# A change to a kernel

A Trainium2 kernel in Tile. Each change is traced through the code before it is run; then its result is given, and at the end why.

## The inputs

From the reference program:

~~~python
D_MODEL = 1024
BATCH = 1
SEQ = 256
DEPTH = 2
HEAD_DIM = 64
A_HEADS = 6
A_KV_HEADS = 2
B_HEADS = 6
C_HEADS = 4
C_KV_HEADS = 2
MIX_WIDTH = HEAD_DIM * (A_HEADS + B_HEADS + C_HEADS)
PROJ_WIDTHS = (A_HEADS * HEAD_DIM, A_KV_HEADS * HEAD_DIM, A_KV_HEADS * HEAD_DIM,
               B_HEADS * HEAD_DIM, B_HEADS * HEAD_DIM, B_HEADS * HEAD_DIM,
               C_HEADS * HEAD_DIM, C_KV_HEADS * HEAD_DIM, C_KV_HEADS * HEAD_DIM)
PROJ_WIDTH = sum(PROJ_WIDTHS)
ROPE_THETA = 10000.0
GRID_W = 64
Q_BLOCK = 128
DILATED_PATTERNS = ((128, 1), (512, 4), (2048, 16))
LOCAL_HALF_WINDOW = 128
LOCAL_BLOCK = 128
PEER_HEADS = 8
N_KEYS = 128
N_EXPERTS = N_KEYS * N_KEYS
PEER_TOPK = 16
PEER_DK = 128
PEER_CHUNK = 128
NORM_EPS = 1e-6
NEG_INF = -1e30
ATTN_SCALE = HEAD_DIM ** -0.5
kernel_name = "hybrid_parallel_heads_peer_encoder"
_drawn_inputs = setup_inputs
def setup_inputs(seed: int = 0) -> dict:
    key = jax.random.key(seed)
    ks = jax.random.split(key, 12)
    f32 = jnp.float32
    nrm = lambda k, shape: jax.random.normal(k, shape, dtype=f32)
    return {
        "x": nrm(ks[0], (BATCH, SEQ, D_MODEL)),
        "attn_norm": 1.0 + 0.02 * nrm(ks[1], (DEPTH, D_MODEL)),
        "w_in": nrm(ks[2], (DEPTH, D_MODEL, PROJ_WIDTH)) * D_MODEL ** -0.5,
        "qk_gain": 1.0 + 0.02 * nrm(ks[3], (DEPTH, 3, 2, HEAD_DIM)),
        "sink_logits": 0.5 * nrm(ks[4], (DEPTH, C_HEADS)),
        "out_norm": 1.0 + 0.02 * nrm(ks[5], (DEPTH, MIX_WIDTH)),
        "w_out": nrm(ks[6], (DEPTH, MIX_WIDTH, D_MODEL)) * MIX_WIDTH ** -0.5,
        "ffn_norm": 1.0 + 0.02 * nrm(ks[7], (DEPTH, D_MODEL)),
        "peer_wq": nrm(ks[8], (DEPTH, D_MODEL, PEER_HEADS * PEER_DK)) * D_MODEL ** -0.5,
        "peer_keys": nrm(ks[9], (DEPTH, PEER_HEADS, 2, N_KEYS, PEER_DK // 2)) * (PEER_DK // 2) ** -0.5,
        "peer_u": nrm(ks[10], (DEPTH, N_EXPERTS, D_MODEL)) * D_MODEL ** -0.5,
        "peer_v": nrm(ks[11], (DEPTH, N_EXPERTS, D_MODEL)) * PEER_HEADS ** -0.5,
    }
def setup_inputs(seed=0):
    import zlib
    import numpy as np
    out = dict(_drawn_inputs(seed))
    spreads = {}
    factors = {'sink_logits': 8.0}
    for name, (base, spread) in spreads.items():
        noise = np.random.default_rng([zlib.crc32(name.encode()), seed]).standard_normal(out[name].shape)
        drawn = base * np.exp(spread * noise) if base else spread * noise
        out[name] = __import__('jax').numpy.asarray(drawn.astype(out[name].dtype))
    for name, factor in factors.items():
        out[name] = (out[name] * factor).astype(out[name].dtype)
    return out
~~~

## The kernel

This version passes the check below. Parts that the changes do not touch are left out, as marked.

~~~python
import math
from contextlib import ExitStack
import concourse.bass as bass
import concourse.tile as tile
from concourse import mybir
from concourse._compat import with_exitstack
F32 = mybir.dt.float32
I32 = mybir.dt.int32
BF = mybir.dt.bfloat16
U32 = mybir.dt.uint32
AF = mybir.ActivationFunctionType
OP = mybir.AluOpType
AX = mybir.AxisListType
# ... lines 14 to 19 stand in the diff
NK = 640
C_ID = 0
C_IO = 128
C_BB = 144
# ... lines 24 to 33 stand in the diff
    wp = ctx.enter_context(tc.tile_pool(name="wp", bufs=N8))
    t4 = ctx.enter_context(tc.tile_pool(name="t4", bufs=N4))
    sp = ctx.enter_context(tc.tile_pool(name="sp", bufs=2))
    pp = ctx.enter_context(tc.tile_pool(name="pp", bufs=4, space=PSUM))
    pa = ctx.enter_context(tc.tile_pool(name="pa", bufs=1, space=PSUM))
    def big(name):
        return t4.tile([128, 1024], F32, tag="t4", name=name)
    def slab(name):
        return wp.tile([128, 2048], F32, tag="w8", name=name)
    def bank(tag, name):
        return pa.tile([128, 512], F32, tag=tag, name=name)
    def ps(name):
        return pp.tile([128, 512], F32, tag="ps", name=name)
    X = cp.tile([128, 2, 1024], F32, name="X")
    CON = cp.tile([128, C_END - C_BB], F32, name="CON")
    CI = cp.tile([128, C_BB], F32, name="CI")
    ident = CI[:, C_ID:C_ID + 128]
    iota = CI[:, C_IO:C_IO + 16]
    biasB = CON[:, 0:512].rearrange("p (b k) -> p b k", b=2)
    biasC = CON[:, 512:1024].rearrange("p (b k) -> p b k", b=2)
# ... lines 54 to 60 stand in the diff
    FG = cp.tile([128, 1024], F32, name="FG")
    GA = cp.tile([128, 24], F32, name="GA")
    SK = cp.tile([128, 4], F32, name="SK")
# ... lines 64 to 73 stand in the diff
            return WKV[l][2].rearrange("p (k c) -> p k c", k=8)[:, k, :]
        i = (0 if c0 == 0 else 3) + k // 4
        return WKV[l][i].rearrange("p (k c) -> p k c", k=4)[:, k % 4, :]
    def w_qi(l, k, c):
        return WQI[l][2 * c + k // 4].rearrange("p (k c) -> p k c", k=4)[:, k % 4, :]
    def w_o(l, m, z):
        return WO[l][m // 2].rearrange("p (m c) -> p m c", m=2)[:, m % 2, z * 512:(z + 1) * 512]
    def w_q(l, k, h):
        return WQ[l][h // 2].rearrange("p (k c) -> p k c", k=8)[:, k, (h % 2) * 128:(h % 2) * 128 + 128]
    QG = {}
    def load_small(l):
        if l:
            nc.sync.dma_start(GA, gains[l])
        g = QG[l] = big(f"qkg{l}")
        nc.sync.dma_start(g[:, :768], qkg[l].partition_broadcast(128))
    def load_late(l):
        nc.sync.dma_start(KEYS, keys[l])
        nc.sync.dma_start(SK, sinks[l].partition_broadcast(128))
        nc.sync.dma_start(FG, ffn_gain[l].partition_broadcast(128))
    def rope_tables(l):
        gv = QG[l][:, :768].rearrange("p (w s d) -> p w s d", w=2, s=6)
        for b in range(2):
# ... lines 96 to 122 stand in the diff
        sq = big(f"{name}_sq")
        ss = sp.tile([128, 2], F32, tag="ss", name=f"{name}_ss")
# ... lines 125 to 138 stand in the diff
    RH = {}
    def norm_h(l, b):
# ... lines 141 to 147 stand in the diff
        RH[l, b] = rms_of(X[:, b, :], f"h{l}{b}", f"rh{b}")
    def qk_rope(raw, h0, nh, groups, b, name):
        cs = slice(h0 * 64, (h0 + nh) * 64)
        rawv = raw[:, cs].rearrange("p (h d) -> p h d", d=64)
        t1 = big(f"{name}_t1")
        t2 = big(f"{name}_t2")
        a1 = t1[:, :nh * 64].rearrange("p (h d) -> p h d", d=64)
        a2 = t2[:, :nh * 64].rearrange("p (h d) -> p h d", d=64)
# ... lines 156 to 171 stand in the diff
            for c in range(q):
# ... lines 173 to 191 stand in the diff
            if c0 == 0:
                nc.scalar.activation(raw[:, :512], p, AF.Copy, scale=r)
                yield
                yield from qk_rope(raw, 0, 8, ((0, 2, 1), (2, 6, 3)), b, f"kr{l}{b}")
            elif c0 == 512:
                nc.scalar.activation(raw[:, 512:640], p[:, :128], AF.Copy, scale=r)
                nc.scalar.activation(V[:, b, :128], p[:, 128:256], AF.Copy, scale=r)
                yield
                yield from qk_rope(raw, 8, 2, ((0, 2, 5),), b, f"ks{l}{b}")
            else:
                nc.scalar.activation(V[:, b, 128:], p, AF.Copy, scale=r)
            yield
# ... lines 204 to 210 stand in the diff
    def proj_q(l, b):
        raw = QRAW[l, b] = big(f"qraw{l}{b}")
# ... lines 213 to 219 stand in the diff
                yield
    def rope_q(l, b):
# ... lines 222 to 227 stand in the diff
        yield
    def pair_info(p):
        if p < 3:
            return 0, [(p + 3 * s, s) for s in range(2)]
        if p < 6:
            return 1, [(2 * (p - 3) + s, 2 + 2 * (p - 3) + s) for s in range(2)]
        return 2, [(p - 6 + 2 * s, 8 + s) for s in range(2)]
    KTILE = [0, 0, 0, 1, 2, 3, 4, 4]
    H2, H2T = {}, {}
    GROUPS = ((0, 3), (3, 6), (6, 8))
    RF = {}
    def attn(l, b, filler=None):
        idle = filler is not None
        mix = [(bank(f"acc{z}", f"mix{l}{b}{z}") if idle else ps(f"mix{l}{b}{z}")).rearrange("p (m q) -> p m q", m=4)
               for z in range(2)]
        mT = big(f"mT{l}{b}").rearrange("p (m q) -> p m q", m=8)
        sq = big(f"msq{l}{b}").rearrange("p (m q) -> p m q", m=8)
        SC, PR, PTT, SM = {}, {}, {}, {}
        def scores(g):
            SC[g] = [ps(f"sc{l}{b}{g}{s}") for s in range(2)]
# ... lines 248 to 254 stand in the diff
            m = sp.tile([128, 4], F32, tag="am", name=f"m{l}{b}{g}")
            nm = sp.tile([128, 4], F32, tag="anm", name=f"nm{l}{b}{g}")
            ls = sp.tile([128, 4], F32, tag="als", name=f"l{l}{b}{g}")
            src = {}
            for i in range(2):
                kind, _ = pair_info(2 * g + i)
                for s in range(2):
# ... lines 262 to 294 stand in the diff
            PT = big(f"PT{l}{b}{g}").rearrange("p (t j q) -> p t j q", t=2, j=4)
# ... lines 296 to 302 stand in the diff
            hds = []
            for i in range(2):
                kind, hd = pair_info(2 * g + i)
                hds += [(h % 2, 3 * kind + h // 2, vh, 2 * i + s) for s, (h, vh) in enumerate(hd)]
            lo = [a for a in hds if a[0] == 0]
            hi = [a for a in hds if a[0] == 1]
# ... lines 309 to 315 stand in the diff
        def leave(g):
            m0, m1 = GROUPS[g]
            for a, e in ((m0, min(m1, 4)), (max(m0, 4), m1)):
# ... lines 319 to 325 stand in the diff
        def project(g):
            m0, m1 = GROUPS[g]
            if idle and g == 0:
                pw = pa.tile([128, 1024], F32, tag="hm", name=f"wo{l}{b}{g}")
                pz = [pw[:, 0:512], pw[:, 512:1024]]
            else:
                pz = [ps(f"wo{l}{b}{g}{z}") for z in range(2)]
# ... lines 333 to 354 stand in the diff
                steps(filler, n)
        scores(0)
        yield
        softmax(0)
        yield
        scores(1)
        yield
        softmax(1)
        yield
        divide(0)
        wait(4)
        yield
        if idle:
            keys_t(l, 1, 4, 5)
        values(0)
        scores(2)
        yield
        divide(1)
        softmax(2)
        yield
        pv(0)
        values(1)
        scores(3)
        yield
        divide(2)
# ... lines 380 to 386 stand in the diff
        divide(3)
        yield
        yield from project(0)
        pv(2)
        values(3)
        yield
        leave(1)
        yield
        p1 = project(1)
        next(p1)
        yield
        pv(3)
        yield
        leave(2)
        yield
        yield from p1
        yield from project(2)
# ... lines 404 to 410 stand in the diff
        yield
        RF[l, b] = rms_of(X[:, b, :], f"f{l}{b}", f"rf{b}")
        yield
    def mixer_in(l, b):
# ... lines 415 to 421 stand in the diff
        BEST[l, b] = sp.tile([128, 8, 16], F32, tag="best", name=f"best{l}{b}")
        EF[l, b] = sp.tile([128, 128], F32, tag="ef", name=f"ef{l}{b}", bufs=1)
# ... lines 424 to 442 stand in the diff
        pq = ps(f"rq{nm}")
# ... lines 444 to 450 stand in the diff
        nc.scalar.activation(q2[:, :n * 128], pq[:, :n * 128], AF.Copy)
        yield
        sS = sp.tile([128, 2, 256], F32, tag="sS", name=f"sS{nm}", bufs=1)
# ... lines 454 to 460 stand in the diff
        yield
        val = sp.tile([128, 2, 2, 16], F32, tag="rval", name=f"rv{nm}")[:, :, :n]
        idx = sp.tile([128, 2, 2, 16], U32, tag="ridx", name=f"ri{nm}")[:, :, :n]
        scr = sp.tile([128, 2, 128], F32, tag="rscr", name=f"rscr{nm}", bufs=1)
        pos = sp.tile([128, 2, 16], U32, tag="rpos", name=f"rpos{nm}")[:, :n]
        FX = {}
        for hh in range(n):
            yield from top16(*[(val[:, p, hh, :], idx[:, p, hh, :], sS[:, p, hh * 128:(hh + 1) * 128], scr[:, p, :])
                               for p in range(2)])
            FX[hh] = sp.tile([128, 2, 16, 16], BF, tag="fx", name=f"fx{nm}{hh}")
            for p in range(2):
# ... lines 472 to 481 stand in the diff
            yield from top16((BEST[l, b][:, h0 + hh, :], pos[:, hh, :], c, scr[:, 0, :112]))
        ia = sp.tile([128, 2, 16], I32, tag="ia", name=f"ia{nm}")[:, :n]
# ... lines 484 to 513 stand in the diff
        yield
# ... lines 515 to 526 stand in the diff
    ROW, ACC = {}, {}
    def fetch(l, b, s):
# ... lines 529 to 534 stand in the diff
    def weigh(l, b, s):
        a = ACT[l, b]
        nc.scalar.activation(a[:, s:s + 2], DOT[l, b][:, s:s + 2], AF.Gelu)
        gate = GATE[l, b].rearrange("p h k -> p (h k)")
        for i in range(s, s + 2):
            nc.scalar.activation(a[:, i:i + 1], a[:, i:i + 1], AF.Copy, scale=gate[:, i:i + 1])
        for i in range(s, s + 2):
            d = DG[l, b, i] = sp.tile([128, 128], F32, tag="dg", name=f"dg{l}{b}{i}", bufs=6)
            nc.scalar.activation(d, ident, AF.Copy, scale=a[:, i:i + 1])
    def gather_up(l, b, s):
        for i in range(s, s + 2):
            for h in range(2):
                nc.tensor.matmul(ACC[l, b][h], DG[l, b, i], ROW[l, b, i][:, 1024 + h * 512:1536 + h * 512],
                                 start=(i == 0), stop=(i == 127), skip_group_check=True)
# ... lines 549 to 555 stand in the diff
        DOT[l, b] = sp.tile([128, 128], F32, tag="dot", name=f"dot{l}{b}")
        ACT[l, b] = sp.tile([128, 128], F32, tag="act", name=f"act{l}{b}")
        mixer_in(l, b)
    uv_rows = (uv0, uv1)
    def run(*gens):
        gens = list(gens)
        while gens:
            for g in list(gens):
                if next(g, 0) == 0:
                    gens.remove(g)
    def chain(*gens):
        for g in gens:
            for _ in g:
                yield 1
    def once(f, *a):
        f(*a)
        yield 1
    def steps(gen, n):
        for _ in range(n):
            if next(gen, 0) == 0:
                return
    def rest(gen):
        for _ in gen:
            pass
    HEADS = ((0, 1), (1, 1), (2, 2), (4, 2), (6, 2))
# ... lines 581 to 587 stand in the diff
    load_small(0)
    load(wkv, WKV, 0, "wkv", (3, 4))
# ... lines 590 to 620 stand in the diff
                steps(rq, 1)
# ... lines 622 to 644 stand in the diff
                    rq = chain(*[route(l, 1, *h) for h in HEADS])
                if b == 1 and s == 16 and l + 1 < L:
                    load_small(l + 1)
                    load(wkv, WKV, l + 1, "wkv", range(5))
# ... lines 649 to 656 stand in the diff
                open_block(l, 1)
        rest(bg)
        settle(l, 1)
def _constants():
    import numpy as np
    p = np.arange(128)
    con = np.zeros((128, C_END), np.float32)
    con[:, C_ID:C_ID + 128] = np.eye(128, dtype=np.float32)
    con[:, C_IO:C_IO + 16] = np.arange(16)
    k = np.arange(256)
    bB = np.zeros((128, 2, 256), np.float32)
    bC = np.zeros((128, 2, 256), np.float32)
    tab = np.zeros((128, 2, 4, 64), np.float32)
    e = np.arange(64)
    f64 = (10000.0 ** (-np.arange(0, 64, 2) / 64.0)).astype(np.float32)
    f32 = (10000.0 ** (-np.arange(0, 32, 2) / 32.0)).astype(np.float32)
    for b in range(2):
        q = (p + 128 * b)[:, None]
        d = np.abs(q - k[None, :])
        cnt = np.zeros((128, 256))
        for w, r in ((128, 1), (512, 4), (2048, 16)):
            half = w // (2 * r)
            cnt += (d % r == 0) & (d // r <= half)
        bB[:, b] = np.where(cnt > 0, np.log(np.maximum(cnt, 1)), -1e30)
        bC[:, b] = np.where(d <= 128, 0.0, -1e30)
        pos = (p + 128 * b).astype(np.float32)[:, None]
        row, col = np.floor(pos / 64), pos % 64
        angA = np.where(e[None, :] < 32, row, col).astype(np.float32) * f32[e % 16][None, :]
        ang1 = pos * f64[e % 32][None, :]
        sgA = np.where(e % 32 < 16, -1.0, 1.0)
        sg1 = np.where(e < 32, -1.0, 1.0)
        tab[:, b, 0] = np.cos(angA.astype(np.float64))
        tab[:, b, 1] = np.sin(angA.astype(np.float64)) * sgA
        tab[:, b, 2] = np.cos(ang1.astype(np.float64))
        tab[:, b, 3] = np.sin(ang1.astype(np.float64)) * sg1
    con[:, C_BB:C_BB + 512] = bB.reshape(128, 512)
    con[:, C_BC:C_BC + 512] = bC.reshape(128, 512)
    con[:, C_TAB:C_TAB + 512] = tab.reshape(128, 512)
    return con
def kernel(x, attn_norm, w_in, qk_gain, sink_logits, out_norm, w_out, ffn_norm, peer_wq, peer_keys,
           peer_u, peer_v):
    import numpy as np
    import concourse.bacc as _bacc
    from concourse.bass_utils import run_bass_kernel_spmd as _run
    A = [np.asarray(t) for t in (x, attn_norm, w_in, qk_gain, sink_logits, out_norm, w_out, ffn_norm,
                                 peer_wq, peer_keys, peer_u, peer_v)]
    x, attn_norm, w_in, qk_gain, sink_logits, out_norm, w_out, ffn_norm, peer_wq, peer_keys, peer_u, peer_v = A
    L = w_in.shape[0]
    b = np.cumsum([0, 384, 128, 128, 384, 384, 384, 256, 128, 128])
    qa, ka, va, qb, kb, vb, qc, kc, vc = [w_in[:, :, b[i]:b[i + 1]] for i in range(9)]
    def heads(t, order):
        s = t.reshape(L, 1024, -1, 64)[:, :, order]
# ... lines 709 to 712 left out
    wkv = np.concatenate([ka, kb, kc, va, vb, vc], axis=2)
    wkv = np.concatenate([slabs(wkv[:, :, :512], 512, 4), slabs(wkv[:, :, 512:768], 256, 8),
                          slabs(wkv[:, :, 768:], 512, 4)], axis=1)
    wqi = slabs(np.concatenate([heads(qa, [0, 3, 1, 4, 2, 5]), qb, heads(qc, [0, 2, 1, 3])], axis=2), 512, 4)
    uv = [np.concatenate([peer_u[l], peer_v[l]], axis=1) for l in range(2)]
    keys = peer_keys.transpose(0, 2, 4, 1, 3).reshape(L, 128, 8, 128)
    gains = np.concatenate([attn_norm.reshape(L, 8, 128).transpose(0, 2, 1),
                            out_norm.reshape(L, 8, 128).transpose(0, 2, 1),
                            ffn_norm.reshape(L, 8, 128).transpose(0, 2, 1)], axis=2)
# ... lines 722 to 724 left out
    gs = np.concatenate([g[:, 0:2][:, :, swA], g[:, 2:][:, :, sw1]], axis=1)
    qkg = np.concatenate([g, gs], axis=1).reshape(L, 768)
    arrays = {
        "x": x.reshape(256, 1024), "wkv": wkv, "wqi": wqi, "w_out": slabs(w_out, 1024, 2),
# ... lines 729 to 732 left out
    feeds, args = {}, []
    for name, a in arrays.items():
        a = np.ascontiguousarray(a)
        feeds[f"in_{name}_dram"] = a
        args.append(nc.dram_tensor(f"in_{name}_dram", a.shape, mybir.dt.from_np(a.dtype), kind="ExternalInput").ap())
    args.append(nc.dram_tensor("out_0_dram", (256, 1024), F32, kind="ExternalOutput").ap())
    with tile.TileContext(nc) as tc:
        tile_trunk(tc, *args)
    r = _run(nc, [feeds], core_ids=[0])
    return r.results[0]["out_0_dram"].reshape(1, 256, 1024)
~~~

## The check

Each version is built for the chip and then run in the instruction-level simulator with its race detector on. The run must end, and the outputs must be finite and agree with the reference within bounds. A version can fail by a data race, a semaphore race, a deadlock, NaN or inf, wrong values, a read of memory that it has not written, or a refusal by the build. The simulator fills memory that was never written with NaN and refuses most reads of bytes that still belong to an earlier tile. Tile gives a tile its slot at its first write; tiles of one tag take their slots in the order in which the code first writes them, while other ready work may be reordered; a deadlock over slots is found when the kernel is built.

## Change 1, to the kernel above

~~~diff
--- before.py
+++ after.py
@@ -14,6 +14,8 @@
 PSUM = bass.MemoryType.PSUM
 NEG = -3.0e38
 N8 = 15
+DVE_SHARE = 1.15
+PE_SHARE = 0.72
 N4 = 9
 EPS = 1e-6
 NKV = 1280
@@ -24,10 +26,26 @@
 C_BC = 656
 C_TAB = 1168
 C_END = 1680
+class Meter:
+    def __init__(self, engine, base, column):
+        self.engine, self.base, self.column, self.spent = engine, base, column, 0.0
+    def __getattr__(self, name):
+        f = getattr(self.engine, name)
+        def issue(*args, **kw):
+            n = 0
+            for a in (*args, *kw.values()):
+                shape = getattr(a, "shape", None)
+                if shape is not None:
+                    n = max(n, math.prod(shape[1:]))
+            self.spent += self.base + self.column * n
+            return f(*args, **kw)
+        return issue
 @with_exitstack
 def tile_trunk(ctx: ExitStack, tc: tile.TileContext, x, wkv, wq_in, w_out, wq, keys, uv0, uv1,
                cons, qkg, sinks, gains, ffn_gain, out):
     nc = tc.nc
+    dve = Meter(nc.vector, 0.09, 1 / 960)
+    pe = Meter(nc.tensor, 0.0, 4 / 2400)
     L = wkv.shape[0]
     ctx.enter_context(tc.manual_schedule())
     cp = ctx.enter_context(tc.tile_pool(name="cp", bufs=1))
@@ -54,7 +72,7 @@
     tab = CON[:, 1024:1536].rearrange("p (b t d) -> p b t d", b=2, t=4)
     iox = cp.tile([128, 16, 16], BF, name="iox")
     ones = cp.tile([128, 1], F32, name="ones")
-    nc.vector.memset(ones, 1.0)
+    dve.memset(ones, 1.0)
     KT = cp.tile([128, 5, 256], F32, name="KT")
     V = cp.tile([128, 2, NK], F32, name="V")
     KEYS = cp.tile([128, 8, 128], F32, name="KEYS")
@@ -64,10 +82,12 @@
     RT = cp.tile([128, 2, 2, 6, 64], F32, name="RT")
     QT = cp.tile([128, 8, 128], F32, name="QT")
     WKV, WQI, WO, WQ = {}, {}, {}, {}
-    def load(src, dst, l, name, tiles):
+    def load(src, dst, l, name, tiles, parts=1):
         for i in tiles:
             t = slab(f"{name}{l}_{i}")
-            nc.sync.dma_start(t, src[l, i])
+            for z in range(parts):
+                cs = slice(z * (2048 // parts), (z + 1) * (2048 // parts))
+                nc.sync.dma_start(t[:, cs], src[l, i, :, cs])
             dst.setdefault(l, []).append(t)
     def w_kv(l, k, c0, n):
         if n == 256:
@@ -96,27 +116,27 @@
             for m in range(3):
                 for w in range(2):
                     t = 2 * (m > 0) + w
-                    nc.vector.tensor_tensor(
+                    dve.tensor_tensor(
                         out=RT[:, b, w, 2 * m:2 * m + 2, :], in0=gv[:, w, 2 * m:2 * m + 2, :],
                         in1=tab[:, b, t:t + 1, :].to_broadcast([128, 2, 64]), op=OP.mult)
-                    nc.vector.tensor_scalar(RT[:, b, w, 2 * m, :], RT[:, b, w, 2 * m, :],
+                    dve.tensor_scalar(RT[:, b, w, 2 * m, :], RT[:, b, w, 2 * m, :],
                                             0.125, None, OP.mult)
     def rsqrt(a, n, name, tag="rs_r"):
         t = sp.tile([128, n], I32, tag="rs_i", name=f"{name}_i")
         w = sp.tile([128, n], F32, tag="rs_w", name=f"{name}_w")
         h = sp.tile([128, n], F32, tag="rs_h", name=f"{name}_h")
         r = sp.tile([128, n], F32, tag=tag, name=f"{name}_r")
-        nc.vector.tensor_scalar(t, a.bitcast(I32), 1, None, OP.logical_shift_right)
-        nc.vector.tensor_scalar(h, a, -0.5, None, OP.mult)
-        nc.vector.tensor_scalar(t, t, -1.0, float(0x5F3759DF), OP.mult, OP.add)
+        dve.tensor_scalar(t, a.bitcast(I32), 1, None, OP.logical_shift_right)
+        dve.tensor_scalar(h, a, -0.5, None, OP.mult)
+        dve.tensor_scalar(t, t, -1.0, float(0x5F3759DF), OP.mult, OP.add)
         src = t.bitcast(F32)
         for _ in range(3):
             if n == 1:
-                nc.vector.scalar_tensor_tensor(out=w, in0=src, scalar=h[:, 0:1], in1=src, op0=OP.mult, op1=OP.mult)
+                dve.scalar_tensor_tensor(out=w, in0=src, scalar=h[:, 0:1], in1=src, op0=OP.mult, op1=OP.mult)
             else:
-                nc.vector.tensor_tensor(out=w, in0=src, in1=src, op=OP.mult)
-                nc.vector.tensor_tensor(out=w, in0=w, in1=h, op=OP.mult)
-            nc.vector.scalar_tensor_tensor(out=r, in0=w, scalar=1.5, in1=src, op0=OP.add, op1=OP.mult)
+                dve.tensor_tensor(out=w, in0=src, in1=src, op=OP.mult)
+                dve.tensor_tensor(out=w, in0=w, in1=h, op=OP.mult)
+            dve.scalar_tensor_tensor(out=r, in0=w, scalar=1.5, in1=src, op0=OP.add, op1=OP.mult)
             src = r
         return r
     def rms_of(src, name, tag="rs_r"):
@@ -125,14 +145,14 @@
         for z in range(2):
             nc.scalar.activation(sq[:, z * 512:(z + 1) * 512], src[:, z * 512:(z + 1) * 512], AF.Square,
                                  scale=1.0 / 32, accum_out=ss[:, z:z + 1])
-        nc.vector.tensor_scalar(ss[:, 0:1], ss[:, 0:1], ss[:, 1:2], EPS, OP.add, OP.add)
+        dve.tensor_scalar(ss[:, 0:1], ss[:, 0:1], ss[:, 1:2], EPS, OP.add, OP.add)
         return rsqrt(ss[:, 0:1], 1, name, tag)
     def transposes(src, n, dst_evac, name):
         for j0 in range(0, n, 4):
             m = min(4, n - j0)
             p = ps(f"{name}_{j0}")
             for j in range(m):
-                nc.tensor.transpose(p[:, j * 128:(j + 1) * 128],
+                pe.transpose(p[:, j * 128:(j + 1) * 128],
                                     src[:, (j0 + j) * 128:(j0 + j + 1) * 128], ident)
             dst_evac(j0, m, p[:, :m * 128].rearrange("p (j t) -> p j t", t=128))
     HT = {}
@@ -141,7 +161,7 @@
         h = big(f"hT{l}{b}")
         HT[l, b] = h.rearrange("p (k t) -> p k t", k=8)
         def ev(j0, m, p):
-            nc.vector.tensor_tensor(out=HT[l, b][:, j0:j0 + m, :], in0=p,
+            dve.tensor_tensor(out=HT[l, b][:, j0:j0 + m, :], in0=p,
                                     in1=GA[:, j0:j0 + m].unsqueeze(2).to_broadcast([128, m, 128]),
                                     op=OP.mult)
         transposes(X[:, b, :], 8, ev, f"hTp{l}{b}")
@@ -156,16 +176,16 @@
         nc.scalar.activation(t1[:, :nh * 64], raw[:, cs], AF.Square, scale=0.125)
         ss = sp.tile([128, nh], F32, tag="qss", name=f"{name}_ss")
         yield
-        nc.vector.tensor_reduce(out=ss, in_=a1, axis=AX.X, op=OP.add)
-        nc.vector.tensor_scalar(ss, ss, EPS, None, OP.add)
+        dve.tensor_reduce(out=ss, in_=a1, axis=AX.X, op=OP.add)
+        dve.tensor_scalar(ss, ss, EPS, None, OP.add)
         yield
         r = rsqrt(ss, nh, f"{name}_r")
         yield
-        nc.vector.tensor_tensor(out=rawv, in0=rawv, in1=r.unsqueeze(2).to_broadcast([128, nh, 64]),
+        dve.tensor_tensor(out=rawv, in0=rawv, in1=r.unsqueeze(2).to_broadcast([128, nh, 64]),
                                 op=OP.mult)
         yield
         for f, n, s in groups:
-            nc.vector.tensor_tensor(out=a1[:, f:f + n, :], in0=rawv[:, f:f + n, :],
+            dve.tensor_tensor(out=a1[:, f:f + n, :], in0=rawv[:, f:f + n, :],
                                     in1=RT[:, b, 0, s:s + 1, :].to_broadcast([128, n, 64]), op=OP.mult)
             q = 2 if s < 2 else 1
             e = 32 // q
@@ -173,19 +193,21 @@
                 for z in range(2):
                     o = c * 32 + z * e
                     i = c * 32 + (1 - z) * e
-                    nc.vector.tensor_tensor(out=a2[:, f:f + n, o:o + e], in0=rawv[:, f:f + n, i:i + e],
+                    dve.tensor_tensor(out=a2[:, f:f + n, o:o + e], in0=rawv[:, f:f + n, i:i + e],
                                             in1=RT[:, b, 1, s:s + 1, o:o + e].to_broadcast([128, n, e]),
                                             op=OP.mult)
             yield
-        nc.vector.tensor_tensor(out=rawv, in0=a1, in1=a2, op=OP.add)
+        dve.tensor_tensor(out=rawv, in0=a1, in1=a2, op=OP.add)
     KRAW = {}
     KCH = ((0, 512), (512, 256), (768, 512))
-    def proj_kv(l, b):
-        raw = KRAW[l, b] = big(f"kraw{l}{b}")
-        for c0, n in KCH:
+    def proj_kv(l, b, pieces=KCH):
+        if (l, b) not in KRAW:
+            KRAW[l, b] = big(f"kraw{l}{b}")
+        raw = KRAW[l, b]
+        for c0, n in pieces:
             p = ps(f"pkv{l}{b}{c0}")
             for k in range(8):
-                nc.tensor.matmul(p[:, :n], HT[l, b][:, k, :], w_kv(l, k, c0, n), start=(k == 0), stop=(k == 7))
+                pe.matmul(p[:, :n], HT[l, b][:, k, :], w_kv(l, k, c0, n), start=(k == 0), stop=(k == 7))
                 if k % 2 == 1:
                     yield
             r = RH[l, b][:, 0:1]
@@ -204,7 +226,7 @@
     def keys_t(l, b, j0, j1):
         p = ps(f"kT{l}{b}{j0}")[:, :(j1 - j0) * 128]
         for j in range(j0, j1):
-            nc.tensor.transpose(p[:, (j - j0) * 128:(j - j0 + 1) * 128],
+            pe.transpose(p[:, (j - j0) * 128:(j - j0 + 1) * 128],
                                 KRAW[l, b][:, j * 128:(j + 1) * 128], ident)
         nc.scalar.activation(KT[:, j0:j1, b * 128:(b + 1) * 128], p.rearrange("p (j t) -> p j t", t=128), AF.Copy)
     QRAW = {}
@@ -213,7 +235,7 @@
         for c in range(2):
             p = ps(f"pq{l}{b}{c}")
             for k in range(8):
-                nc.tensor.matmul(p, HT[l, b][:, k, :], w_qi(l, k, c),
+                pe.matmul(p, HT[l, b][:, k, :], w_qi(l, k, c),
                                  start=(k == 0), stop=(k == 7))
                 if k == 7:
                     nc.scalar.activation(raw[:, c * 512:(c + 1) * 512], p, AF.Copy, scale=RH[l, b][:, 0:1])
@@ -222,6 +244,8 @@
         raw = QRAW[l, b]
         yield from qk_rope(raw, 0, 16, ((0, 6, 0), (6, 6, 2), (12, 4, 4)), b, f"qr{l}{b}")
         yield
+    def queries_t(l, b):
+        raw = QRAW[l, b]
         def ev(j0, m, p):
             nc.scalar.activation(QT[:, j0:j0 + m, :], p, AF.Copy)
         transposes(raw, 8, ev, f"qT{l}{b}")
@@ -248,7 +272,7 @@
             for i in range(2):
                 pr = 2 * g + i
                 for s in range(2):
-                    nc.tensor.matmul(SC[g][s][:, i * 256:(i + 1) * 256], QT[s * 64:(s + 1) * 64, pr, :],
+                    pe.matmul(SC[g][s][:, i * 256:(i + 1) * 256], QT[s * 64:(s + 1) * 64, pr, :],
                                      KT[s * 64:(s + 1) * 64, KTILE[pr], :], start=True, stop=True)
         def softmax(g):
             P = PR[g] = big(f"P{l}{b}{g}").rearrange("p (j k) -> p j k", j=4)
@@ -262,33 +286,33 @@
                     j = 2 * i + s
                     sv = SC[g][s][:, i * 256:(i + 1) * 256]
                     if kind == 0:
-                        nc.vector.tensor_reduce(out=m[:, j:j + 1], in_=sv, axis=AX.X, op=OP.max)
+                        dve.tensor_reduce(out=m[:, j:j + 1], in_=sv, axis=AX.X, op=OP.max)
                         src[j] = sv
                     else:
                         bias = (biasB if kind == 1 else biasC)[:, b, :]
-                        nc.vector.tensor_tensor_reduce(out=P[:, j, :], in0=sv, in1=bias, scale=1.0,
+                        dve.tensor_tensor_reduce(out=P[:, j, :], in0=sv, in1=bias, scale=1.0,
                                                        scalar=NEG, op0=OP.add, op1=OP.max,
                                                        accum_out=m[:, j:j + 1])
                         src[j] = P[:, j, :]
             if g == 3:
-                nc.vector.tensor_tensor(out=m, in0=m, in1=SK, op=OP.max)
-            nc.vector.tensor_scalar(nm, m, -1.0, None, OP.mult)
+                dve.tensor_tensor(out=m, in0=m, in1=SK, op=OP.max)
+            dve.tensor_scalar(nm, m, -1.0, None, OP.mult)
             for j in range(4):
                 nc.scalar.activation(P[:, j, :], src[j], AF.Exp, bias=nm[:, j:j + 1], scale=1.0,
                                      accum_out=ls[:, j:j + 1])
             es = None
             if g == 3:
                 es = sp.tile([128, 4], F32, tag="aes", name=f"es{l}{b}")
-                nc.vector.tensor_tensor(out=es, in0=SK, in1=nm, op=OP.add)
+                dve.tensor_tensor(out=es, in0=SK, in1=nm, op=OP.add)
                 nc.scalar.activation(es, es, AF.Exp)
             SM[g] = ls, es
         def divide(g):
             P = PR[g]
             ls, es = SM[g]
             if es is not None:
-                nc.vector.tensor_tensor(out=ls, in0=ls, in1=es, op=OP.add)
-            nc.vector.reciprocal(ls, ls)
-            nc.vector.tensor_tensor(out=P, in0=P, in1=ls.unsqueeze(2).to_broadcast([128, 4, 256]),
+                dve.tensor_tensor(out=ls, in0=ls, in1=es, op=OP.add)
+            dve.reciprocal(ls, ls)
+            dve.tensor_tensor(out=P, in0=P, in1=ls.unsqueeze(2).to_broadcast([128, 4, 256]),
                                     op=OP.mult)
         def values(g):
             P = PR[g]
@@ -296,7 +320,7 @@
             for t in range(2):
                 p = ps(f"pt{l}{b}{g}{t}")
                 for j in range(4):
-                    nc.tensor.transpose(p[:, j * 128:(j + 1) * 128], P[:, j, t * 128:(t + 1) * 128], ident)
+                    pe.transpose(p[:, j * 128:(j + 1) * 128], P[:, j, t * 128:(t + 1) * 128], ident)
                 nc.scalar.activation(PT[:, t, :, :], p.rearrange("p (j q) -> p j q", j=4), AF.Copy)
             PTT[g] = PT
         def pv(g):
@@ -309,7 +333,7 @@
             for pair in zip(lo, hi):
                 for t in range(2):
                     for o, mt, vh, j in pair:
-                        nc.tensor.matmul(mix[mt // 4][o * 64:o * 64 + 64, mt % 4, :], V[:, t, vh * 64:(vh + 1) * 64],
+                        pe.matmul(mix[mt // 4][o * 64:o * 64 + 64, mt % 4, :], V[:, t, vh * 64:(vh + 1) * 64],
                                          PTT[g][:, t, j, :], start=(t == 0), stop=(t == 1),
                                          skip_group_check=True)
         RM = {}
@@ -319,7 +343,7 @@
                 if a >= e:
                     continue
                 src = mix[a // 4][:, a % 4:a % 4 + e - a, :]
-                nc.vector.tensor_tensor(out=mT[:, a:e, :], in0=src,
+                dve.tensor_tensor(out=mT[:, a:e, :], in0=src,
                                         in1=GA[:, 8 + a:8 + e].unsqueeze(2).to_broadcast([128, e - a, 128]),
                                         op=OP.mult)
                 nc.scalar.activation(sq[:, a:e, :], src, AF.Square)
@@ -333,22 +357,22 @@
             def norm():
                 t = ps(f"mss{l}{b}{g}")
                 for m in range(m0, m1):
-                    nc.tensor.matmul(t[:, 0:1], sq[:, m, :], ones, start=(m == m0), stop=(m == m1 - 1))
+                    pe.matmul(t[:, 0:1], sq[:, m, :], ones, start=(m == m0), stop=(m == m1 - 1))
                 ss = sp.tile([128, 1], F32, tag="mss", name=f"mssb{l}{b}{g}")
-                nc.vector.tensor_scalar(ss, t[:, 0:1], 1.0 / (128 * (m1 - m0)), EPS, OP.mult, OP.add)
+                dve.tensor_scalar(ss, t[:, 0:1], 1.0 / (128 * (m1 - m0)), EPS, OP.mult, OP.add)
                 return rsqrt(ss, 1, f"mr{l}{b}{g}")
             if g == 2:
                 r = norm()
             for z in range(2):
                 for m in range(m0, m1):
-                    nc.tensor.matmul(pz[z], mT[:, m, :], w_o(l, m, z),
+                    pe.matmul(pz[z], mT[:, m, :], w_o(l, m, z),
                                      start=(m == m0), stop=(m == m1 - 1))
                 if g < 2 and z == 0:
                     r = norm()
                 yield
             for z in range(2):
                 xs = X[:, b, z * 512:(z + 1) * 512]
-                nc.vector.scalar_tensor_tensor(out=xs, in0=pz[z], scalar=r[:, 0:1], in1=xs,
+                dve.scalar_tensor_tensor(out=xs, in0=pz[z], scalar=r[:, 0:1], in1=xs,
                                                op0=OP.mult, op1=OP.add)
         def wait(n):
             if idle:
@@ -380,7 +404,6 @@
         softmax(3)
         yield
         pv(1)
-        wait(1)
         values(2)
         yield
         leave(0)
@@ -404,7 +427,7 @@
         h2t = big(f"h2T{l}{b}").rearrange("p (k t) -> p k t", k=8)
         H2T[l, b] = h2t
         def ev(j0, m, p):
-            nc.vector.tensor_tensor(out=h2t[:, j0:j0 + m, :], in0=p,
+            dve.tensor_tensor(out=h2t[:, j0:j0 + m, :], in0=p,
                                     in1=GA[:, 16 + j0:16 + j0 + m].unsqueeze(2).to_broadcast([128, m, 128]),
                                     op=OP.mult)
         transposes(X[:, b, :], 8, ev, f"h2Tp{l}{b}")
@@ -415,7 +438,7 @@
         H2[l, b] = pa.tile([128, 1024], F32, tag="hm", name=f"h2p{l}{b}")
         for z in range(2):
             hs = slice(z * 512, (z + 1) * 512)
-            nc.vector.scalar_tensor_tensor(out=H2[l, b][:, hs], in0=X[:, b, hs], scalar=RF[l, b][:, 0:1],
+            dve.scalar_tensor_tensor(out=H2[l, b][:, hs], in0=X[:, b, hs], scalar=RF[l, b][:, 0:1],
                                            in1=FG[:, hs], op0=OP.mult, op1=OP.mult)
     BEST, EF, EI, DOT, DONE, GATE, ACT = {}, {}, {}, {}, {}, {}, {}
     def route_alloc(l, b):
@@ -424,19 +447,19 @@
         GATE[l, b] = sp.tile([128, 8, 16], F32, tag="gate", name=f"gate{l}{b}")
     def top16(*lists):
         for val, idx, src, scr in lists:
-            nc.vector.max(out=val[:, 0:8], in_=src)
+            dve.max(out=val[:, 0:8], in_=src)
         yield
         for val, idx, src, scr in lists:
-            nc.vector.match_replace(out=scr, in_to_replace=val[:, 0:8], in_values=src, imm_value=NEG)
+            dve.match_replace(out=scr, in_to_replace=val[:, 0:8], in_values=src, imm_value=NEG)
         yield
         for val, idx, src, scr in lists:
-            nc.vector.max(out=val[:, 8:16], in_=scr)
+            dve.max(out=val[:, 8:16], in_=scr)
         yield
         for val, idx, src, scr in lists:
-            nc.vector.max_index(out=idx[:, 0:8], in_max=val[:, 0:8], in_values=src)
+            dve.max_index(out=idx[:, 0:8], in_max=val[:, 0:8], in_values=src)
         yield
         for val, idx, src, scr in lists:
-            nc.vector.max_index(out=idx[:, 8:16], in_max=val[:, 8:16], in_values=scr)
+            dve.max_index(out=idx[:, 8:16], in_max=val[:, 8:16], in_values=scr)
         yield
     def route(l, b, h0, n):
         nm = f"{l}{b}{h0}"
@@ -444,7 +467,7 @@
         for hh in range(n):
             h = h0 + hh
             for k in range(8):
-                nc.tensor.matmul(pq[:, hh * 128:(hh + 1) * 128], w_q(l, k, h),
+                pe.matmul(pq[:, hh * 128:(hh + 1) * 128], w_q(l, k, h),
                                  H2T[l, b][:, k, :], start=(k == 0), stop=(k == 7))
             yield
         q2 = sp.tile([128, 256], F32, tag="q2", name=f"q2{nm}", bufs=1)
@@ -454,7 +477,7 @@
         pk = [ps(f"rs{nm}{p}") for p in range(2)]
         for hh in range(n):
             for p in range(2):
-                nc.tensor.matmul(pk[p][:, hh * 128:(hh + 1) * 128], q2[p * 64:(p + 1) * 64, hh * 128:(hh + 1) * 128],
+                pe.matmul(pk[p][:, hh * 128:(hh + 1) * 128], q2[p * 64:(p + 1) * 64, hh * 128:(hh + 1) * 128],
                                  KEYS[p * 64:(p + 1) * 64, h0 + hh, :], start=True, stop=True)
         for p in range(2):
             nc.scalar.activation(sS[:, p, :n * 128], pk[p][:, :n * 128], AF.Copy, scale=RF[l, b][:, 0:1])
@@ -472,10 +495,10 @@
                 nc.scalar.activation(FX[hh][:, p], idx[:, p, hh, :].unsqueeze(2).to_broadcast([128, 16, 16]),
                                      AF.Copy, scale=128.0 if p == 0 else 1.0)
             c = sp.tile([128, 112], F32, tag="rc", name=f"rc{nm}{hh}")
-            nc.vector.tensor_tensor(out=c[:, :64].rearrange("p (a b) -> p a b", a=4),
+            dve.tensor_tensor(out=c[:, :64].rearrange("p (a b) -> p a b", a=4),
                                     in0=val[:, 0, hh, 0:4].unsqueeze(2).to_broadcast([128, 4, 16]),
                                     in1=val[:, 1, hh, :].unsqueeze(1).to_broadcast([128, 4, 16]), op=OP.add)
-            nc.vector.tensor_tensor(out=c[:, 64:].rearrange("p (a b) -> p a b", a=12),
+            dve.tensor_tensor(out=c[:, 64:].rearrange("p (a b) -> p a b", a=12),
                                     in0=val[:, 0, hh, 4:16].unsqueeze(2).to_broadcast([128, 12, 4]),
                                     in1=val[:, 1, hh, 0:4].unsqueeze(1).to_broadcast([128, 12, 4]), op=OP.add)
             yield
@@ -484,30 +507,30 @@
         ib = sp.tile([128, 2, 16], I32, tag="ib", name=f"ib{nm}")[:, :n]
         aw = sp.tile([128, 2, 16], F32, tag="aw", name=f"aw{nm}")[:, :n]
         ab = sp.tile([128, 2, 2, 16], BF, tag="ab", name=f"ab{nm}")[:, :, :n]
-        nc.vector.tensor_scalar(ia, pos.bitcast(I32), 4, None, OP.logical_shift_right)
-        nc.vector.tensor_scalar(ib, pos, 48.0, -48.0, OP.max, OP.add)
-        nc.vector.tensor_scalar(ib, ib, 2, None, OP.logical_shift_right)
-        yield
-        nc.vector.tensor_tensor(out=aw, in0=ia, in1=ib, op=OP.max)
-        nc.vector.tensor_copy(ab[:, 0], aw)
+        dve.tensor_scalar(ia, pos.bitcast(I32), 4, None, OP.logical_shift_right)
+        dve.tensor_scalar(ib, pos, 48.0, -48.0, OP.max, OP.add)
+        dve.tensor_scalar(ib, ib, 2, None, OP.logical_shift_right)
+        yield
+        dve.tensor_tensor(out=aw, in0=ia, in1=ib, op=OP.max)
+        dve.tensor_copy(ab[:, 0], aw)
         t1 = sp.tile([128, 2, 16], F32, tag="rt1", name=f"rt1{nm}")[:, :n]
-        nc.vector.tensor_scalar(t1, aw, 4.0, 48.0, OP.mult, OP.add)
-        nc.vector.scalar_tensor_tensor(out=t1, in0=aw, scalar=16.0, in1=t1, op0=OP.mult, op1=OP.min)
-        nc.vector.tensor_tensor(out=ab[:, 1], in0=pos, in1=t1, op=OP.subtract)
+        dve.tensor_scalar(t1, aw, 4.0, 48.0, OP.mult, OP.add)
+        dve.scalar_tensor_tensor(out=t1, in0=aw, scalar=16.0, in1=t1, op0=OP.mult, op1=OP.min)
+        dve.tensor_tensor(out=ab[:, 1], in0=pos, in1=t1, op=OP.subtract)
         yield
         cs = slice(16 * h0, 16 * (h0 + n))
         for hh in range(n):
             eq = sp.tile([128, 2, 16, 16], BF, tag="eq", name=f"eq{nm}{hh}", bufs=1)
-            nc.vector.tensor_tensor(out=eq, in0=ab[:, :, hh, :].unsqueeze(2).to_broadcast([128, 2, 16, 16]),
+            dve.tensor_tensor(out=eq, in0=ab[:, :, hh, :].unsqueeze(2).to_broadcast([128, 2, 16, 16]),
                                     in1=iox.unsqueeze(1).to_broadcast([128, 2, 16, 16]), op=OP.is_equal)
             yield
-            nc.vector.tensor_tensor(out=eq, in0=eq, in1=FX[hh], op=OP.mult)
+            dve.tensor_tensor(out=eq, in0=eq, in1=FX[hh], op=OP.mult)
             yield
-            nc.vector.tensor_reduce(out=EF[l, b][:, 16 * (h0 + hh):16 * (h0 + hh) + 16],
+            dve.tensor_reduce(out=EF[l, b][:, 16 * (h0 + hh):16 * (h0 + hh) + 16],
                                     in_=eq.rearrange("p w x k -> p k (w x)"), axis=AX.X, op=OP.add)
             yield
         ei = sp.tile([128, 32], I32, tag="ei", name=f"ei{nm}", bufs=4)
-        nc.vector.tensor_copy(ei[:, :16 * n], EF[l, b][:, cs])
+        dve.tensor_copy(ei[:, :16 * n], EF[l, b][:, cs])
         for hh in range(n):
             EI[l, b, h0 + hh] = ei[:, 16 * hh:16 * hh + 16]
         DONE.setdefault((l, b), set()).update(range(h0, h0 + n))
@@ -515,12 +538,12 @@
         g = GATE[l, b][:, h0:h0 + n, :]
         best = BEST[l, b][:, h0:h0 + n, :]
         s = sp.tile([128, 2], F32, tag="gs", name=f"gs{nm}")[:, :n]
-        nc.vector.tensor_tensor(out=g, in0=best, in1=best[:, :, 0:1].to_broadcast([128, n, 16]), op=OP.subtract)
+        dve.tensor_tensor(out=g, in0=best, in1=best[:, :, 0:1].to_broadcast([128, n, 16]), op=OP.subtract)
         nc.scalar.activation(g, g, AF.Exp)
         yield
-        nc.vector.tensor_reduce(out=s, in_=g, axis=AX.X, op=OP.add)
-        nc.vector.reciprocal(s, s)
-        nc.vector.tensor_tensor(out=g, in0=g, in1=s.unsqueeze(2).to_broadcast([128, n, 16]), op=OP.mult)
+        dve.tensor_reduce(out=s, in_=g, axis=AX.X, op=OP.add)
+        dve.reciprocal(s, s)
+        dve.tensor_tensor(out=g, in0=g, in1=s.unsqueeze(2).to_broadcast([128, n, 16]), op=OP.mult)
         GATED.setdefault((l, b), set()).update(range(h0, h0 + n))
         yield
     GATED = {}
@@ -529,6 +552,8 @@
         t = ROW[l, b, s] = slab(f"uv{l}{b}{s}")
         nc.gpsimd.indirect_dma_start(out=t, out_offset=None, in_=uv_rows[l],
                                      in_offset=bass.IndirectOffsetOnAxis(ap=EI[l, b, s // 16][:, s % 16:s % 16 + 1], axis=0))
+    def dots(l, b, s):
+        t = ROW[l, b, s]
         nc.vector.scalar_tensor_tensor(out=t[:, :1024], in0=t[:, :1024], scalar=1.0, in1=H2[l, b], op0=OP.mult,
                                        op1=OP.mult, accum_out=DOT[l, b][:, s:s + 1])
     DG = {}
@@ -549,7 +574,7 @@
     def settle(l, b):
         for z in range(2):
             xs = X[:, b, z * 512:(z + 1) * 512]
-            nc.vector.tensor_tensor(out=xs, in0=xs, in1=ACC[l, b][z], op=OP.add)
+            dve.tensor_tensor(out=xs, in0=xs, in1=ACC[l, b][z], op=OP.add)
             if l == L - 1:
                 nc.sync.dma_start(out[b * 128:(b + 1) * 128, z * 512:(z + 1) * 512], xs)
     def open_block(l, b):
@@ -581,7 +606,7 @@
     nc.sync.dma_start(X[:, 0, :], x[0:128, :])
     nc.sync.dma_start(CI, cons[:, :C_BB])
     nc.sync.dma_start(GA, gains[0])
-    load(wkv, WKV, 0, "wkv", (0, 1))
+    load(wkv, WKV, 0, "wkv", (0, 1), 2)
     nc.sync.dma_start(X[:, 1, :], x[128:256, :])
     load(wkv, WKV, 0, "wkv", (2,))
     nc.sync.dma_start(CON[:, 1024:], cons[:, C_TAB:])
@@ -590,31 +615,34 @@
     load(wq_in, WQI, 0, "wqi", range(4))
     nc.sync.dma_start(CON[:, :1024], cons[:, C_BB:C_TAB])
     load_late(0)
-    nc.vector.tensor_copy(iox, iota.unsqueeze(2).to_broadcast([128, 16, 16]))
+    dve.tensor_copy(iox, iota.unsqueeze(2).to_broadcast([128, 16, 16]))
     norm_h(0, 0)
     kv = proj_kv(0, 0)
     steps(kv, 4)
     norm_h(0, 1)
     rope_tables(0)
-    run(kv)
+    rest(kv)
     rest(proj_q(0, 0))
-    rp = rope_q(0, 0)
+    rest(rope_q(0, 0))
     keys_t(0, 0, 0, 4)
     keys_t(0, 0, 4, 5)
     for l in range(L):
         if l:
             norm_h(l, 1)
         load(w_out, WO, l, "wo", range(4))
-        kv = proj_kv(l, 1)
+        rest(proj_kv(l, 1, KCH[:2]))
         if l == 0:
-            run(kv, rp)
-        else:
-            rest(kv)
+            rest(queries_t(0, 0))
+        keys_t(l, 1, 0, 4)
+        values1 = proj_kv(l, 1, KCH[2:])
+        at = attn(l, 0, values1)
+        steps(at, 5)
+        rest(values1)
         load(wq, WQ, l, "wq", range(4))
-        keys_t(l, 1, 0, 4)
+        rest(at)
+        open_block(l, 0)
+        route_alloc(l, 0)
         pq1 = proj_q(l, 1)
-        rest(attn(l, 0, pq1))
-        route_alloc(l, 0)
         rq = chain(*[route(l, 0, *h) for h in HEADS])
         def routed(h, b):
             while len(GATED.get((l, b), ())) < min(h + 1, 8):
@@ -622,23 +650,31 @@
         while 0 not in DONE.get((l, 0), ()):
             steps(rq, 1)
             steps(pq1, 1)
+        bg = chain(pq1, rope_q(l, 1), queries_t(l, 1), attn(l, 1))
+        fetch(l, 0, 0)
         rest(pq1)
-        open_block(l, 0)
-        bg = chain(rope_q(l, 1), attn(l, 1))
+        routed(1, 0)
         for b in range(2):
             ACC[l, b] = [bank(f"acc{z}", f"acc{l}{b}{z}") for z in range(2)]
+            d0, p0 = dve.spent, pe.spent
             for s in range(128):
                 routed(min(s // 16 + 1, 7) if s % 16 else s // 16, b)
-                fetch(l, b, s)
+                if b or s:
+                    fetch(l, b, s)
+                dots(l, b, s)
                 if b == 1 and s == 1:
                     settle(l, 0)
-                steps(rq, 2)
-                steps(bg, 1)
+                turn = 0
+                while dve.spent - d0 < DVE_SHARE * (s + 1) and pe.spent - p0 < PE_SHARE * (s + 1):
+                    gens = (rq, bg) if turn % 2 == 0 else (bg, rq)
+                    if next(gens[0], 0) == 0 and next(gens[1], 0) == 0:
+                        break
+                    turn += 1
                 if s % 2:
                     weigh(l, b, s - 1)
                     if s > 1:
                         gather_up(l, b, s - 3)
-                if b == 0 and s == 96:
+                if b == 0 and s == 100:
                     rest(bg)
                     rest(rq)
                     route_alloc(l, 1)
@@ -649,8 +685,8 @@
                     rope_tables(l + 1)
                     bg = chain(once(norm_h, l + 1, 0), proj_kv(l + 1, 0), once(keys_t, l + 1, 0, 0, 4),
                                once(keys_t, l + 1, 0, 4, 5), once(load, wq_in, WQI, l + 1, "wqi", range(4)),
-                               once(load_late, l + 1), proj_q(l + 1, 0), rope_q(l + 1, 0))
-                if b == 1 and s == 64:
+                               once(load_late, l + 1), proj_q(l + 1, 0), rope_q(l + 1, 0), queries_t(l + 1, 0))
+                if b == 1 and s == 72:
                     rest(rq)
             gather_up(l, b, 126)
             if b == 0:
~~~

### Trace

1. The hunks in order.
   - Constants DVE_SHARE 1.15 and PE_SHARE 0.72 are added, with class `Meter` and the wrappers `dve` and `pe`. They forward calls and add up `spent`.
   - `load` gains `parts`, which splits one slab DMA into column halves (tag w8).
   - Most vector and tensor calls are renamed to the wrappers.
   - `proj_kv` gains `pieces`; `queries_t` is split from `rope_q` (QT, tag ps).
   - `wait(1)` leaves `attn`.
   - `fetch` loses its product, which moves to `dots` (H2 in PSUM, DOT, ROW).
   - The prologue splits wkv 0 and 1 and calls `rest` where it called `run`.
   - The layer head uses the V piece of `proj_kv` as attn's filler and moves `open_block` up. `pq1` moves behind attention, and row 0 is fetched early.
   - The loop paces `rq` and `bg` by a budget instead of 2 and 1 steps. The forced finish moves from s=96 to s=100, and for b=1 from 64 to 72.

2. Does `Meter` change any operand? `issue` returns `f(*args, **kw)` unchanged, and `self.spent` is a real attribute, so `__getattr__` is not used for it. Operands stay legal. The halves of `load` are columns 0:1024 and 1024:2048, which together cover the slab.

3. Is all of K and V written before attention of block 0 reads it? `KCH[:2]` writes raw columns 0:640 and V[:, 1, :128]. `keys_t(l, 1, 0, 4)` fills KT 0..3. `steps(at, 5)` runs to the yield after `wait(4)`, so four matmul yields of the third piece are issued. `rest(values1)` then issues `nc.scalar.activation(V[:, b, 128:], p, AF.Copy, scale=r)`. Only after that does `rest(at)` reach `keys_t(l, 1, 4, 5)`, and `pv(0)` after it. KT 4 is read first in `scores(3)`. The removed `wait(1)` has nothing left to step.

4. QT: for l=0 `rest(queries_t(0, 0))` precedes attention. For l=1 `queries_t(l + 1, 0)` is in `bg`, finished by `rest(bg)`. Block 1's `queries_t` stands before `attn(l, 1)` and after block 0's attention has been issued. The order is right.

5. Slots of t4 (9): at block 0's attention hT(l,1) stays live. Beside it stand at most P3, PT2, mT, msq and one or two more, so fewer than 9. For w8 (15): at `load(w_out...)` WKV 5 + WQI 4 + WO 4 = 13. WQ is loaded after `rest(values1)`, the last WKV reader, giving 12, and row 0 makes 13. During the b=0 loop WO 4 + WQ 4 leave 7 rows.

6. `dots(l, 0, 0)` reads ROW[l, 0, 0], written by the early `fetch(l, 0, 0)` after DONE holds head 0. `if b or s` avoids a second fetch. H2 comes from `open_block(l, 0)`, now earlier. This holds.

7. How far can `rq` now run ahead, and what limits it? `ei` has `bufs=4`, but each block makes five ei tiles: head 0, head 1, heads 2-3, 4-5 and 6-7. Call block 0's tiles e0..e4 and block 1's f0..f4. Each is read by `fetch` through `EI[l, b, s // 16]`, so e4 is live from its write until `fetch(l, 0, 127)`. While e4 lives, only f0, f1 and f2 fit. f3 needs e4's slot, whether slots rotate or come from a free pool.

8. The old pace: from s=97 to 127 at two steps gives 62 steps. A one-head route has about 22 yields and a two-head route about 37, so f2 comes near step 80 and f3 in b=1. The old code never wrote f3 before `fetch(l, 0, 127)` was issued.

9. The new pace, by `Meter`. PE charge for `bg` after d0, p0: queries_t 8×0.213=1.7, scores 16×0.427=6.8, values 32×0.213=6.8, pv 6.8, projections 16×0.853=13.7, norms 1.7 and h2T 1.7, in all about 39. Block 0's route has heads 0 and 1 issued before p0 by `routed(1, 0)`. Six heads × 10 × 0.213 = 12.8 remain. The sum at s=100 is about 52.
   DVE charge: rope_q about 8, attn and its norms about 21, six heads about 5.4 each plus about 4 for their routes, near 66 in total.

10. Are those below the budget at s=100? Budgets at s=101 are 1.15×102=117 and 0.72×102=73. Unused credit is about 51 on DVE and 21 on PE. Credit accumulates because d0 and p0 are set once per block, and the loop's `break` on empty generators does not spend it.

11. At s=100 the block runs `rest(bg)`, `rest(rq)` and `route_alloc(l, 1)`, and `rq` becomes the block 1 chain. At s=101 the while loop runs it, with `bg` empty, so every turn advances `rq`. Reaching f3's `dve.tensor_copy(ei[:, :16 * n], EF[l, b][:, cs])` costs six heads: DVE about 38 and PE about 12.8. Both are inside the credit, so f3 is written in code order at s=101, after `dots(l, 0, 101)`. A 10-µs error in the DVE sum, or 5 on PE, would not alter this.

12. Does the wait for e4 resolve? f3's copy sits on VectorE and waits for fetches up to 127 on GpSimd. The chain already needs rows 102..127, 26 slabs, with at most 15 in w8 (WQ holds 4). Those slabs are freed by `gather_up`, after `weigh`, after `dots(l, 0, 102...)`. These dots are issued on VectorE behind f3's copy. The Trainium skill gives VectorE a strict FIFO queue. So f3 waits for fetch 127, which waits for a slab, which waits for dots behind f3: a cycle.

13. Could reordering break the cycle? Other ready work may be reordered before the streams are fixed, but the kernel enters `tc.manual_schedule()`, which suggests code order is kept. If it were not kept, dots could overtake and the cycle would go. This is the main doubt.

14. Remaining places. KEYS: `load_late(l + 1)` in `bg` from b=1, s=17 would overwrite keys before an unfinished route read them, yet the burst completes route(l,1) in block 0's code, so this closes. EF with bufs=1: block 0's last reader is issued by `rest(rq)`. In block 0 itself e4 needs e0, whose last fetch is s=15. The DVE budget by then is 18, below the roughly 30 that `rq` alone needs to reach e4.

15. Weighing: operands, data order and first reads hold. The unspent budget drives block 1's routing past the four ei slots while e4 is still needed, at a point fixed by the code and not by timing. The forecast is a deadlock over slots, found while building.

Verdict before the run: it deadlocks (chance of passing: 24 in 100).

### Result

The version deadlocked.

~~~text
DeadlockException: Deadlock detected!
Tile uv00113_3238 (needed by I-3241, InstDMACopy from kernel.py::553) is waiting for a slot of tag 'w8' of pool 'wp' (bufs=15); all of that tag's slots are held by uv00100_2659, uv00101_2667, uv00102_3125, uv00103_3133, uv00104_3149, uv00105_3154, uv00106_3170, uv00107_3175, uv00108_3191, uv00109_3196, uv00110_3212, uv00111_3217, uv00112_3233, uv0098_2638, uv0099_2643.
Tile ei014_3006 (needed by I-3007, InstTensorCopy from kernel.py::41) is waiting for a slot of tag 'ei' of pool 'sp' (bufs=4); all of that tag's slots are held by ei006_2362, ei010_2732, ei011_2800, ei012_2903.
If the tiles on a line above must be live at the same time, raise bufs= for their tag or give some of them another tag.
  line 775, in kernel: with tile.TileContext(nc) as tc:
~~~

## Trying a fix

Steps 11 and 12 found this: ei014 is f3, and ei006, ei010, ei011, ei012 are e4, f0, f1, f2; uv00113 is the row stuck behind it. f4 would follow within block 0 too, so six slots are needed; capping the routing instead would expose KEYS to `load_late(l + 1)`.

~~~diff
--- before.py
+++ after.py
@@ -530,5 +530,5 @@
                                     in_=eq.rearrange("p w x k -> p k (w x)"), axis=AX.X, op=OP.add)
             yield
-        ei = sp.tile([128, 32], I32, tag="ei", name=f"ei{nm}", bufs=4)
+        ei = sp.tile([128, 32], I32, tag="ei", name=f"ei{nm}", bufs=6)
         dve.tensor_copy(ei[:, :16 * n], EF[l, b][:, cs])
         for hh in range(n):
~~~

With six slots e4 and all five tiles of block 1 live together, so no copy waits for fetch 127. Block 1's tiles after the first reuse slots whose fetches precede s=96. Two more slots cost 256 bytes per partition, likely free in 224 KiB. The remaining risk is the part of the build the deadlock hid: block 1's loop with the next layer's slabs, and whether the routing ends before KEYS is reloaded, which the credit of trace steps 9 to 11 supports. Chance of passing: 83 in 100.

The patched version passed the check.

The build ends and the run agrees, so six `ei` slots cure the fault for the check; it was not run on a chip. No order is added, the pacing and its burst stay, and the price is 256 bytes per partition. How much space was free was estimated over left-out lines. The pass does not prove the KEYS margin: `load_late(l + 1)` still relies on the credit, with no `rest(rq)` ahead of it.

## Why change 1 failed

The rule that decides it is that a tile waits at its first write for a free slot of its tag, while an instruction ordered behind that write on the same engine cannot pass it. The check and its message give the first half, and the code order that `tc.manual_schedule()` keeps on VectorE the second. The FIFO does not say which order the build chooses; that the build did not move the later `dots` ahead of f3's copy is shown by the deadlock itself. Before the change, `steps(rq, 2)` allowed 62 steps from s=97 to s=127, too few to reach the copy for heads 4-5 of block 1.

On a chip. The build stops while the instructions are being ordered, so no program exists and nothing reaches a chip.

The trace in hindsight. The forecast was right, and for the right cause: steps 7 and 10 to 12 decided it. Some details are off. Step 12 says "at most 15 in w8 (WQ holds 4)", but the message lists fifteen rows and no WQ slab; the cycle is unaffected. Step 13's doubt, that reordering might let `dots` overtake, is settled: the build deadlocked. Step 5's t4 bound and step 14's claim that the burst completes `route(l,1)` rest on estimates or left-out lines. The latter has almost no margin, about 51 of 51 on VectorE; if the burst stops short, the credit of the following iterations likely ends it still in block 0's code. The patched version's pass fits that but does not measure it. Step 14's "roughly 30" for reaching e4 is low: by step 9's own costs it is about 36, which only widens the gap to 18.

To carry over. When a fixed number of steps is replaced by a budget that accumulates, take the unspent credit at each generator swap and count how many tiles of each small tag the burst writes while the previous block's last tile is still to be read.
